# A change to a kernel

A Trainium2 kernel in Tile. Each change is traced through the code before it is run; then its result is given, and at the end why.

## The inputs

From the reference program:

~~~python
D_MODEL = 1024
BATCH = 1
SEQ = 512
DEPTH = 2
GRID_W = 64
CTX_LEN = 256
N_EVEN = (DEPTH + 1) // 2
N_ODD = DEPTH // 2
N_SUB = 3
D_FF = 2816
HEAD_DIM = 64
NA_HEADS = 12
NA_WIN_ROWS = 8
NA_WIN_COLS = 16
NA_QCOL_BLOCK = 16
NA_KCOL_BLOCK = 32
NA_W = NA_HEADS * HEAD_DIM
FNET_GROUPS = 4
FNET_GROUP_DIM = 64
FNET_W = FNET_GROUPS * FNET_GROUP_DIM
IN_EVEN = 3 * NA_W + FNET_W
MIX_EVEN = NA_W + FNET_W
GQA_Q_HEADS = 8
GQA_KV_HEADS = 2
GQA_Q_W = GQA_Q_HEADS * HEAD_DIM
GQA_KV_W = GQA_KV_HEADS * HEAD_DIM
SGU_GROUPS = 4
SGU_CHUNK = 128
SGU_GROUP_DIM = 128
SGU_W = SGU_GROUPS * SGU_GROUP_DIM
IN_ODD = GQA_Q_W + 2 * GQA_KV_W + 2 * SGU_W
MIX_ODD = GQA_Q_W + SGU_W
Q_BLOCK = 128
ROPE_THETA = 10000.0
EPS = 1e-6
NEG_INF = -1e30
kernel_name = "hybrid_natten_fnet_gqa_sgu_macaron_dit"
_drawn_inputs = setup_inputs
def setup_inputs(seed: int = 0) -> dict:
    key = jax.random.key(seed)
    ks = jax.random.split(key, 20)
    D = D_MODEL
    def nrm(k, shape, scale):
        return jax.random.normal(k, shape, jnp.float32) * scale
    return {
        "x": nrm(ks[0], (BATCH, SEQ, D), 1.0),
        "c": nrm(ks[1], (BATCH, D), 1.0),
        "ctx": nrm(ks[2], (BATCH, CTX_LEN, D), 1.0),
        "c_ctx": nrm(ks[3], (D,), 1.0),
        "norm_g": 1.0 + nrm(ks[4], (DEPTH, N_SUB, D), 0.02),
        "w_mod": nrm(ks[5], (DEPTH, D, N_SUB * 3 * D), 0.5 * D ** -0.5),
        "b_mod": nrm(ks[6], (DEPTH, N_SUB * 3 * D), 0.02),
        "ffn_w_gu": nrm(ks[7], (DEPTH, 2, D, 2 * D_FF), D ** -0.5),
        "ffn_w_down": nrm(ks[8], (DEPTH, 2, D_FF, D), D_FF ** -0.5),
        "w_in_ab": nrm(ks[9], (N_EVEN, D, IN_EVEN), D ** -0.5),
        "w_out_ab": nrm(ks[10], (N_EVEN, MIX_EVEN, D), MIX_EVEN ** -0.5),
        "qk_g_a": 1.0 + nrm(ks[11], (N_EVEN, 2, HEAD_DIM), 0.02),
        "rpb_a": nrm(ks[12], (N_EVEN, NA_HEADS, 2 * NA_WIN_ROWS - 1, 2 * NA_WIN_COLS - 1), 0.05),
        "w_in_cd": nrm(ks[13], (N_ODD, D, IN_ODD), D ** -0.5),
        "w_out_cd": nrm(ks[14], (N_ODD, MIX_ODD, D), MIX_ODD ** -0.5),
        "qk_g_d": 1.0 + nrm(ks[15], (N_ODD, 2, HEAD_DIM), 0.02),
        "v_g_c": 1.0 + nrm(ks[16], (N_ODD, SGU_W), 0.02),
        "w_s_c": nrm(ks[17], (N_ODD, SGU_GROUPS, SGU_CHUNK, SGU_CHUNK), SGU_CHUNK ** -0.5),
        "b_s_c": 1.0 + nrm(ks[18], (N_ODD, SGU_GROUPS, SGU_CHUNK), 0.02),
    }
def setup_inputs(seed=0):
    import zlib
    import numpy as np
    out = dict(_drawn_inputs(seed))
    spreads = {}
    factors = {'ctx': 2.768,
     'norm_g': 6.658,
     'qk_g_a': 8.0,
     'rpb_a': 26.195,
     'qk_g_d': 23.169,
     'v_g_c': 37.985,
     'b_s_c': 40.829}
    for name, (base, spread) in spreads.items():
        noise = np.random.default_rng([zlib.crc32(name.encode()), seed]).standard_normal(out[name].shape)
        drawn = base * np.exp(spread * noise) if base else spread * noise
        out[name] = __import__('jax').numpy.asarray(drawn.astype(out[name].dtype))
    for name, factor in factors.items():
        out[name] = (out[name] * factor).astype(out[name].dtype)
    return out
~~~

## The kernel

This version passes the check below. Parts that the changes do not touch are left out, as marked.

~~~python
import math
from contextlib import ExitStack
import concourse.bass as bass
import concourse.tile as tile
from concourse import mybir
from concourse._compat import with_exitstack
from concourse.masks import make_identity
F32 = mybir.dt.float32
F32R = mybir.dt.float32r
BF16 = mybir.dt.bfloat16
AF = mybir.ActivationFunctionType
ALU = mybir.AluOpType
AX = mybir.AxisListType
PSUM = bass.MemoryType.PSUM
DRAM = bass.MemoryType.DRAM
P = 128
D = 1024
KT = D // P
S = 512
# ... lines 20 to 30 stand in the diff
KEY0 = (0, 64, 192, 256)
LAT = (0, S)
CT = (S, CTX)
LA, LB = (0, 256), (256, 256)
@with_exitstack
def hybrid_backbone_kernel(ctx: ExitStack, tc: tile.TileContext, A: dict, out: bass.AP, stop=None):
    nc = tc.nc
    V, ACT, PE, POOL = nc.vector, nc.scalar, nc.tensor, nc.gpsimd
    const = ctx.enter_context(tc.tile_pool(name="const", bufs=1))
    big = ctx.enter_context(tc.tile_pool(name="big", bufs=1))
    sm = ctx.enter_context(tc.tile_pool(name="sm", bufs=2))
    wraw = ctx.enter_context(tc.tile_pool(name="wraw", bufs=2))
    pp = ctx.enter_context(tc.tile_pool(name="pp", bufs=4, space=PSUM))
    dram = ctx.enter_context(tc.tile_pool(name="dram", bufs=1, space=DRAM))
    def bank():
        return pp.tile([P, 512], F32, tag="ps", name="ps", bufs=4)
    def bank2():
        return pp.tile([P, 1024], F32, tag="pb", name="pb", bufs=2)
# ... lines 49 to 51 left out
    POOL.memset(ones, 1.0)
# ... lines 53 to 57 left out
    hh = big.tile([P, KT, T], F32R, tag="hh", name="hh")
    hl = big.tile([P, KT, T], F32R, tag="hl", name="hl")
    st = {"x": big.tile([P, KT, T], F32, tag="x", name="x")}
# ... lines 61 to 65 left out
    def load_constants():
        for l, name in enumerate(("ab", "cd")):
            g = const.tile([P, 2], F32, name="gq" + name)
            nc.gpsimd.dma_start(g, A["gqk_" + name])
            V.tensor_scalar(g[:, 0:1], g[:, 0:1], HD ** -0.5, None, ALU.mult)
            cst["g", l] = g
        cst["sel", 0] = const_r("sel_ab", [P, 2, 4])
        cst["bsel", 0] = const_r("bsel_ab", [36, 2, P])
        cst["sel", 1] = const_r("sel_cd", [P, 5, 10])
        cst["bsel", 1] = const_r("bsel_cd", [42, 5, P])
        cst["rot"] = const_r("rot", [P, P])
    def vec_index(col0):
        return 1 if col0 >= S else 0
    pending = []
    def pump(n=1):
        for _ in range(n):
            if pending:
                try:
                    next(pending[0])
                except StopIteration:
                    pending.pop(0)
    def drain():
        while pending:
            pump()
    def load_silc(mp):
        silc = mp.tile([P, 2, D], F32, tag="silc", name="silc", bufs=1)
# ... lines 92 to 106 stand in the diff
        for v in vecs:
            md = mod[:, l, v, m0 + k0:m0 + k1]
            V.tensor_tensor(md, md, bmod[:, l, m0 + k0:m0 + k1], op=ALU.add)
            if kind == 1:
                V.scalar_tensor_tensor(gsc[:, v, l * 3 + s, k0:k1], md, 1.0, ng[:, l * 3 + s, k0:k1], ALU.add, ALU.mult)
            if kind == 2:
                V.tensor_scalar(hgt[:, v, l * 3 + s, k0:k1], md, 0.5 if s != 1 else 1.0, None, ALU.mult)
# ... lines 114 to 123 stand in the diff
    def sqrt_table():
        d = sm.tile([P, 1], F32, tag="warm", name="warm")
        ACT.activation(d, ones[:, 0:1], AF.Sqrt)
    def rsqrt_newton(y, v, pool, shape, tag):
        t = pool.tile(shape, F32, tag=tag, name=tag)
        ACT.activation(y, v, AF.Sqrt)
        V.reciprocal(y, y)
        V.tensor_tensor(t, y, y, op=ALU.mult)
        V.tensor_tensor(t, t, v, op=ALU.mult)
        V.tensor_scalar(t, t, -0.5, 1.5, ALU.mult, ALU.add)
        V.tensor_tensor(y, y, t, op=ALU.mult)
    class Norm:
        def __init__(self, c0, n, l, s):
            self.c0, self.n, self.l, self.s = c0, n, l, s
            self.acc = sm.tile([P, 512], F32, tag="nacc", name="nacc", bufs=2)
        def add(self, kt):
            xs = st["x"][:, kt, self.c0:self.c0 + self.n]
            if kt == 0:
                ACT.activation(self.acc[:, :self.n], xs, AF.Square)
            else:
                sq = sm.tile([P, 512], F32, tag="t2", name="t2")
                ACT.activation(sq[:, :self.n], xs, AF.Square)
                V.tensor_tensor(self.acc[:, :self.n], self.acc[:, :self.n], sq[:, :self.n], op=ALU.add)
        def sums(self):
            nt = self.n // P
            ps = bank()
            for i in range(nt):
                PE.matmul(ps[:, i:i + 1], self.acc[:, i * P:(i + 1) * P], ones[:, 0:1], start=True, stop=True)
            ms = sm.tile([P, 4], F32, tag="ms", name="ms")
            V.tensor_scalar(ms[:, :nt], ps[:, :nt], 1.0 / D, EPS, ALU.mult, ALU.add)
            y = sm.tile([P, 4], F32, tag="ry", name="ry")
            rsqrt_newton(y[:, :nt], ms[:, :nt], sm, [P, nt], "rt")
            self.dg = sm.tile([P, 512], F32, tag="t2", name="t2")
            V.tensor_tensor(self.dg[:, :self.n].rearrange("p (a b) -> p a b", a=nt), ident[:, None, :].broadcast_to([P, nt, P]),
                            y[:, :nt, None].broadcast_to([P, nt, P]), op=ALU.mult)
        def spread(self):
            self.rb = bank()
            PE.matmul(self.rb[:, :self.n], ones, self.dg[:, :self.n], start=True, stop=True)
        def tile(self, kt):
            c0, n, l, s = self.c0, self.n, self.l, self.s
            v = vec_index(c0)
            t = sm.tile([P, 512], F32, tag="t2", name="t2")
            V.scalar_tensor_tensor(t[:, :n], st["x"][:, kt, c0:c0 + n], gsc[:, v, l * 3 + s, kt:kt + 1], self.rb[:, :n], ALU.mult, ALU.mult)
            sh = mod[:, l, v, s * 24 + kt:s * 24 + kt + 1]
            hi = hh[:, kt, c0:c0 + n]
            ACT.activation(hi, t[:, :n], AF.Identity, bias=sh)
            V.scalar_tensor_tensor(hl[:, kt, c0:c0 + n], t[:, :n], sh, hi, ALU.add, ALU.subtract)
        def steps(self, w0=1, w1=2):
            for _ in range(w0):
                yield
            self.sums()
            for _ in range(w1):
                yield
            self.spread()
            for kt in range(KT):
                self.tile(kt)
    def wsplit(pool, r, bufs, tag="w"):
        n = r.shape[-1]
        h = pool.tile([P, n], F32R, tag=tag + "h", name="wh", bufs=bufs)
        lo = pool.tile([P, n], F32R, tag=tag + "l", name="wl", bufs=bufs)
        ACT.copy(h, r)
        V.tensor_tensor(lo, r, h, op=ALU.subtract)
        return h, lo
    def wload(src, n=2048, parts=2):
        r = wraw.tile([P, 2048], F32, tag="wr", name="wr")
        nc.sync.dma_start(r[:, :n], src)
        return [r[:, i * n // parts:(i + 1) * n // parts] for i in range(parts)]
    def by_k(w, k=KT):
        h, lo = (a.rearrange("p (k c) -> p k c", k=k) for a in w)
        return [(h[:, i], lo[:, i]) for i in range(k)]
    def mm3(o, wh, wl, rh, rl, start, stop):
        PE.matmul(o, wh, rh, start=start, stop=False)
        PE.matmul(o, wh, rl, start=False, stop=False)
        PE.matmul(o, wl, rh, start=False, stop=stop)
    def mmh(o, w, kt, cs, c0, n, start, stop):
        mm3(o, w[kt][0][:, cs], w[kt][1][:, cs], hh[:, kt, c0:c0 + n], hl[:, kt, c0:c0 + n], start, stop)
# ... lines 200 to 334 stand in the diff
                ACT.copy(ah[:, :n_all], sg[:, :n_all])
                V.tensor_tensor(al[:, :n_all], sg[:, :n_all], ah[:, :n_all], op=ALU.subtract)
                return ah, al
            def activate(b, cb):
                sg = fp.tile([P, T], F32, tag="sg", name="sg", bufs=1)
                for c0, n, g, u in [(0, S, b[0], b[1])] + ([(S, CTX, cb[:, :CTX], cb[:, CTX:])] if with_ctx else []):
                    ACT.activation(sg[:, c0:c0 + n], g, AF.Silu)
                    V.tensor_tensor(sg[:, c0:c0 + n], sg[:, c0:c0 + n], u, op=ALU.mult)
                return finish(sg)
            def mmg(o, w, kt, c0, n, start, stop):
                mm3(o, w[0], w[1], hh[:, kt, c0:c0 + n], hl[:, kt, c0:c0 + n], start, stop)
            def gu_ctx(w):
                cb = bank()
                for j in range(2):
                    for kt in range(KT):
# ... lines 350 to 408 stand in the diff
                POOL.tensor_tensor(f3, a11, a21, op=ALU.subtract)
                POOL.tensor_tensor(a21, a21, a22, op=ALU.add)
                s1 = put(a21)
                POOL.tensor_tensor(a11, a21, a11, op=ALU.subtract)
                s2 = put(a11)
                POOL.tensor_tensor(a12, a12, a11, op=ALU.subtract)
                s4 = put(a12)
# ... lines 416 to 432 stand in the diff
                bb = bank2()
# ... lines 434 to 446 stand in the diff
                p7 = bank()[:, :nh]
                product(p7, s3, *tb[2])
                V.tensor_tensor(u2, p7, u2, op=ALU.add)
                V.tensor_tensor(x5, x5, u2, op=ALU.add)
                V.tensor_tensor(sg[:, H2], sg[:, H2], x5, op=ALU.mult)
                p4 = bank()[:, :nh]
                product(p4, w22, *tb[3])
# ... lines 454 to 469 stand in the diff
                def down(dt, w, c0, n):
                    po = bank()
                    for i in range(nf):
                        cs = slice(i * P, i * P + P)
                        mm3(po[:, :n], w[0][:, cs], w[1][:, cs], acts[i][0][:, c0:c0 + n], acts[i][1][:, c0:c0 + n], i == 0, i == nf - 1)
                    residual(po[:, :n], dt, c0, n, l, s)
                    pump()
                    if norms:
                        nm = norms[vec_index(c0)]
                        nm.add(dt)
                        if dt == KT - 1:
                            pending.append(nm.steps(2, 4) if c0 == 0 else nm.steps(1, 3))
                    elif last:
                        nc.sync.dma_start(out[:, dt], st["x"][:, dt, :S])
                ws = []
                order = [(b, q) for b in range(KT) for q in (LAT, CT)]
                if last:
                    order = [(b, q) for q in (LAT, CT) for b in range(KT)]
                for b, q in order:
# ... lines 489 to 497 stand in the diff
        nl = Norm(*LAT, 0, 0)
# ... lines 499 to 531 stand in the diff
            if kt == 3:
                nctx.sums()
            if kt == 4:
                nctx.spread()
            for k in ((), (), (), (), (0, 1), (2, 3), (4, 5), (6, 7))[kt]:
# ... lines 537 to 543 stand in the diff
            if c0 + w > width:
                continue
            o = rows[:sel.shape[-1], c0:c0 + w]
            sq = sm.tile([P, 512], F32, tag="nacc", name="nacc", bufs=2)
            ACT.activation(sq[:, :w], q[:, c0:c0 + w], AF.Square)
            sh = sm.tile([P, 512], F32R, tag="t2", name="sqh")
            sl = ap.tile([P, 512], F32R, tag="sql", name="sql", bufs=1)
            V.tensor_copy(sh[:, :w], sq[:, :w])
            V.tensor_tensor(sl[:, :w], sq[:, :w], sh[:, :w], op=ALU.subtract)
            PE.matmul(o, sel, sh[:, :w], start=f, stop=False)
            PE.matmul(o, sel, sl[:, :w], start=False, stop=e)
    def rows_inverse(ap, nrow, nrow_c, e, rows, rr):
        parts = []
        used = 0
        for c0, w, n in ((0, S, nrow), (S, CTX, nrow_c)):
            parts.append((c0, w, n, used, used + n * w // e))
            used += n * w // e
        rs = ap.tile([nrow, T], F32, tag="rows", name="rows", bufs=1)
        v = ap.tile([used, e], F32, tag="cv", name="cv", bufs=1)
        if nrow_c < nrow:
            POOL.memset(rs[:, S:], 0.0)
        for c0, w, n, p0, p1 in parts:
            V.tensor_scalar(rs[:n, c0:c0 + w], rows[:n, c0:c0 + w], 1.0 / HD, EPS, ALU.mult, ALU.add)
            nc.sync.dma_start(v[p0:p1], rs[:n, c0:c0 + w].rearrange("r (i e) -> r i e", e=e))
        y = ap.tile([used, e], F32, tag="cy", name="cy", bufs=1)
        rsqrt_newton(y, v, ap, [used, e], "ct")
        for c0, w, n, p0, p1 in parts:
# ... lines 571 to 577 left out
    def transpose(o, p, n):
        for c in range(n):
            PE.transpose(out=o[:, c * P:(c + 1) * P], in_=p[:, c * P:(c + 1) * P], identity=ident)
# ... lines 581 to 587 left out
    def weave(main, filler, share):
        done = 0.0
# ... lines 590 to 598 left out
        for _ in filler:
            pass
    def out_proj(att, wname, l, with_ctx, next_sub):
# ... lines 602 to 607 left out
        norms = [Norm(*q, *next_sub) for q in streams]
        lag = 3
        order = []
# ... lines 611 to 616 left out
        with tc.tile_pool(name="outp%d" % l, bufs=1, reuse_waits="tile") as op:
            ws = []
            for d, q in order:
# ... lines 620 to 622 left out
                po = bank()
# ... lines 624 to 630 left out
    def mixer_even():
        xd = dram.tile([P, KT, T], F32, name="xd")
        with tc.tile_pool(name="mix0", bufs=1, reuse_waits="tile") as mp:
            att = [None] * KT
            def k3(dt):
                return mp.tile([P, T], dt, tag="k3", name="k3", bufs=15)
            with tc.tile_pool(name="in0", bufs=1, reuse_waits="tile") as ip:
# ... lines 638 to 645 left out
                b2 = bank2()
# ... lines 647 to 651 left out
                drain()
# ... lines 653 to 671 left out
                def qk_norm(t):
                    rs = qk_raw[t]
                    rows = bank2()
# ... lines 675 to 708 left out
                for b in range(3):
                    b2 = bank2()
                    banks = [b2[:, :512], b2[:, 512:], bank()]
                    for hf, r in enumerate(wload(A["wv_ab"][b])):
                        w = split(r, 4)
                        for i in range(NTT):
                            o = banks[i // 2][:, (i % 2) * 256:(i % 2) * 256 + 256]
                            ts = slice(i * P, i * P + P)
                            for k in range(4):
                                kt = hf * 4 + k
                                first = hf == 0 and k == 0 and i % 2 == 0
# ... lines 720 to 726 left out
                drain()
# ... lines 728 to 731 left out
                def fourier():
                    cs_h, cs_l = wsplit(ip, wload(A["dft_c"], 256, 1)[0], 1, tag="dft")
                    fw = wload(A["wf_ab"])
                    for g in range(2):
# ... lines 736 to 747 left out
                        for i0 in (0, 3):
                            po = bank2()
# ... lines 750 to 776 left out
                fill = filler()
                def attention():
# ... lines 779 to 785 left out
                    def stage_s(u):
# ... lines 787 to 790 left out
                            keep[t] = (sm.tile([P, 512], F32, tag="nacc", name="al", bufs=2).rearrange("p (a b) -> p a b", a=4), ip.tile([P, 2, P], F32, tag="ac", name="ac", bufs=1))
# ... lines 792 to 796 left out
                            keep[t, a] = [ip.tile([P, 6], F32, tag="sums", name="sums", bufs=2), None, None]
                        sums = keep[t, a][0]
                        ps = bank()
                        s = sm.tile([P, 512], F32, tag="t2", name="t2")
# ... lines 801 to 880 left out
    def mixer_odd():
        with tc.tile_pool(name="mix1", bufs=1, reuse_waits="tile") as mp:
            att = [None] * KT
            def k2(dt):
                return mp.tile([P, S], dt, tag="k2", name="k2", bufs=16)
            with tc.tile_pool(name="in1", bufs=1, reuse_waits="tile") as ip:
# ... lines 887 to 892 left out
                b2 = bank2()
# ... lines 894 to 898 left out
                drain()
                raws = []
                rows = None
                for n in range(6):
# ... lines 903 to 920 left out
                    if n == 1:
                        val = ip.tile([P, NTT, P], F32, name="val")
                        rows = bank2()
# ... lines 924 to 939 left out
                bs = ip.tile([P, 4, P], F32, name="bs")
# ... lines 941 to 944 left out
                def qk_norm():
# ... lines 946 to 949 left out
                    for i, q in enumerate([ktile] + qt):
# ... lines 951 to 956 left out
                        th = ip.tile([P, S], F32R, tag="sqh", name="sqh", bufs=1)
                        tl = ip.tile([P, S], F32R, tag="sql", name="sql", bufs=1)
# ... lines 959 to 964 left out
                        t2 = sm.tile([P, S], F32, tag="nacc", name="nacc", bufs=2)
# ... lines 966 to 976 left out
                def sgu(g, tails):
                    ru, rs = wload(A["wus_cd"][g])
# ... lines 979 to 984 left out
                    u = sm.tile([P, S], F32, tag="t2", name="u")
                    ACT.activation(u, pu, AF.Gelu_apprx_tanh)
                    ws = split(rs)
# ... lines 988 to 992 left out
                    sv = sm.tile([P, S], F32, tag="t2", name="sv")
# ... lines 994 to 996 left out
                def sgu_tail(g, sv, u):
# ... lines 998 to 1001 left out
                    vt = sm.tile([P, 512], F32, tag="nacc", name="vt", bufs=2).rearrange("p (a b) -> p a b", a=4)
# ... lines 1003 to 1008 left out
                    vn = sm.tile([P, 512], F32, tag="nacc", name="vn", bufs=2).rearrange("p (a b) -> p a b", a=4)
# ... lines 1010 to 1013 left out
                    po = bank()
                    for n in range(4):
                        PE.matmul(po[:, n * P:(n + 1) * P], vn[:, n], wsT[:, g], start=True, stop=True)
                    m = sm.tile([P, 512], F32, tag="nacc", name="m", bufs=2).rearrange("p (a b) -> p a b", a=4)
# ... lines 1018 to 1032 left out
                def attention():
# ... lines 1034 to 1044 left out
                            keep[t, a] = [ip.tile([P, 4], F32, tag="sums", name="sums", bufs=2), None]
# ... lines 1046 to 1065 left out
                    def stage_p(u):
# ... lines 1067 to 1071 left out
                        sums, po = keep[t, a]
# ... lines 1073 to 1085 left out
                    for i in range(nu + 2):
# ... lines 1087 to 1089 left out
                        if i >= 2:
                            stage_p(units[i - 2])
                            if late:
                                stage_o(late.pop())
                            if units[i - 2][1:] == (1, 3):
                                late.append(units[i - 2][0])
# ... lines 1096 to 1099 left out
                    stage_o(late.pop())
                pending.append(qk_norm())
                tails = []
                for _ in sgu_all((0, 1), tails):
                    pump()
                drain()
                def filler():
                    yield from sgu_all((2, 3), tails)
                    while tails:
                        step(tails)
                        yield 0.5
                weave(attention(), filler(), 0.25)
            out_proj(att, "wout_cd", 1, False, (1, 2))
    LC = (0, 1)
    def dump(w):
# ... lines 1115 to 1138 stand in the diff
        return np.ascontiguousarray(a)
    def lat(a):
        return a.reshape(8, 8, 8, -1).transpose(1, 0, 2, 3).reshape(512, -1)
    def blocks(w, n):
        k, m = w.shape
        return c(w.reshape(k // 128, 128, m // n, n).transpose(2, 1, 0, 3).reshape(m // n, 128, -1))
    def pairs(b):
        m, p, n = b.shape
        return c(b.reshape(m // 2, 2, p, n).transpose(0, 2, 1, 3).reshape(m // 2, p, 2 * n))
    o = {}
    xt = np.concatenate([lat(i["x"][0]), i["ctx"][0]], axis=0).T
    o["xT"] = c(xt.reshape(8, 128, 768).transpose(1, 0, 2))
    o["cb"] = c(np.broadcast_to(np.stack([i["c"][0], i["c_ctx"]])[None], (128, 2, 1024)))
# ... lines 1152 to 1170 stand in the diff
    o["wqk_ab"] = c(qk.transpose(3, 2, 0, 1, 4).reshape(6, 128, 2048))
    wv = wi[:, 1536:2304].reshape(2, 4, 128, 3, 256)
    o["wv_ab"] = c(wv.transpose(3, 2, 0, 1, 4).reshape(3, 128, 2048))
    o["wf_ab"] = pairs(blocks(wi[:, 2304:], 128))[0]
    o["wout_ab"] = pairs(blocks(i["w_out_ab"][0], 128))
    o["gqk_ab"] = c(np.concatenate([i["qk_g_a"][0], i["qk_g_a"][0]], axis=1).T)
    sel = np.zeros((128, 2, 4), np.float32)
    for a in range(2):
        for h in range(2):
            sel[h * 64:h * 64 + 64, a, 2 * a + h] = 1
    o["sel_ab"] = sel
# ... lines 1182 to 1186 left out
    for n, j in enumerate((0, 1, 3)):
        qcol = (16 * j + np.arange(2)[:, None, None] * 8 + c8[None, None, :] + 0 * r8[None, :, None]).reshape(-1)
        qrow = (0 * np.arange(2)[:, None, None] + 0 * c8[None, None, :] + r8[None, :, None]).reshape(-1)
        k0 = (0, 8, 24, 32)[j]
        kcol = (k0 + np.arange(4)[:, None, None] * 8 + c8[None, None, :] + 0 * r8[None, :, None]).reshape(-1)
        krow = (0 * np.arange(4)[:, None, None] + 0 * c8[None, None, :] + r8[None, :, None]).reshape(-1)
# ... lines 1193 to 1202 left out
    cs = np.zeros((128, 256))
# ... lines 1204 to 1216 left out
    order = [h for t in range(4) for h in (t, t + 4)]
# ... lines 1218 to 1249 left out
def kernel(stop=None, **inputs):
# ... lines 1251 to 1265 left out
~~~

## The check

Each version is built for the chip and then run in the instruction-level simulator with its race detector on. The run must end, and the outputs must be finite and agree with the reference within bounds. A version can fail by a data race, a semaphore race, a deadlock, NaN or inf, wrong values, a read of memory that it has not written, or a refusal by the build. The simulator fills memory that was never written with NaN and refuses most reads of bytes that still belong to an earlier tile. Tile gives a tile its slot at its first write; tiles of one tag take their slots in the order in which the code first writes them, while other ready work may be reordered; a deadlock over slots is found when the kernel is built.

## Change 1, to the kernel above

~~~diff
--- before.py
+++ after.py
@@ -20,11 +20,9 @@
 CTX = 256
 T = S + CTX
 NTT = T // P
-CHUNKS = (4, 4, 4, 4, 2, 4)
-CHUNKS_S = (3, 3, 3, 3, 3, 3, 2, 2)
-NSLOT = 8
+CHUNKS = (3, 3, 3, 3, 3, 3, 2, 2)
 NACT = 3
-NDIRECT = 4
+NDIRECT = (6, 3, 3, 3)
 HD = 64
 EPS = 1e-6
 NA = 768
@@ -92,15 +90,13 @@
         nc.sync.dma_start(silc, A["cb"])
         ACT.activation(silc, silc, AF.Silu)
         return silc
-    def mod_tile(mp, silc, l, m, vecs):
-        w = mp.tile([P, D], F32, tag="wm", name="wm", bufs=3)
-        nc.sync.dma_start(w, A["wmod"][l, m])
+    def mod_row(w, silc, l, m, vecs):
         for v in vecs:
             if v == 1:
                 POOL.tensor_tensor(w, w, silc[:, v], op=ALU.mult)
                 ACT.activation(w, w, AF.Copy, accum_out=mod[:, l, v, m:m + 1])
                 continue
-            junk = mp.tile([P, D], BF16, tag="junk", name="junk", bufs=1)
+            junk = sm.tile([P, D], BF16, tag="t2", name="junk")
             V.tensor_tensor_reduce(junk, w, silc[:, v], 1.0, 0.0, ALU.mult, ALU.add, mod[:, l, v, m:m + 1])
     def mod_finish(l, s, kind, vecs, k0=0, k1=8):
         m0 = s * 24 + kind * 8
@@ -114,10 +110,14 @@
     def mod_jobs(items):
         jobs = []
         for (l, s, kind, vecs) in items:
-            for kt in range(8):
-                def job(mp, silc, l=l, s=s, kind=kind, vecs=vecs, kt=kt):
-                    mod_tile(mp, silc, l, s * 24 + kind * 8 + kt, vecs)
-                    if kt == 7:
+            for kt in range(0, 8, 2):
+                def job(silc, l=l, s=s, kind=kind, vecs=vecs, kt=kt):
+                    m = s * 24 + kind * 8 + kt
+                    w = wraw.tile([P, 2, D], F32, tag="wr", name="wm")
+                    nc.sync.dma_start(w, A["wmod"][l, m:m + 2].rearrange("m p d -> p m d"))
+                    for i in range(2):
+                        mod_row(w[:, i], silc, l, m + i, vecs)
+                    if kt == 6:
                         mod_finish(l, s, kind, vecs)
                 jobs.append(job)
         return jobs
@@ -200,135 +200,41 @@
     def residual(ps_ap, dt, c0, n, l, s):
         xs = st["x"][:, dt, c0:c0 + n]
         V.scalar_tensor_tensor(xs, ps_ap, hgt[:, vec_index(c0), l * 3 + s, dt:dt + 1], xs, ALU.mult, ALU.add)
-    GATE, UP = slice(0, P), slice(P, 2 * P)
     def ffn(l, f, with_ctx, jobs=(), next_sub=None, opening=False):
         s = 0 if f == 0 else 2
         fi = l * 2 + f
         jobs = list(jobs)
         n_all = T if with_ctx else S
-        with tc.tile_pool(name=f"ffn{fi}", bufs=2, reuse_waits="tile") as fp:
-            def load_gu(ft):
-                return sum((by_k(wsplit(fp, r, 6), 4) for r in wload(A["wgu"][fi, ft])), [])
-            def activate(b, cb):
-                sg = fp.tile([P, T], F32, tag="sg", name="sg", bufs=1)
-                for c0, n, g, u in [(0, S, b[0], b[1])] + ([(S, CTX, cb[:, :CTX], cb[:, CTX:])] if with_ctx else []):
-                    ACT.activation(sg[:, c0:c0 + n], g, AF.Silu)
-                    V.tensor_tensor(sg[:, c0:c0 + n], sg[:, c0:c0 + n], u, op=ALU.mult)
-                ah = fp.tile([P, T], F32R, tag="ah", name="ah", bufs=4)
-                al = fp.tile([P, T], F32R, tag="al", name="al", bufs=4)
-                ACT.copy(ah[:, :n_all], sg[:, :n_all])
-                V.tensor_tensor(al[:, :n_all], sg[:, :n_all], ah[:, :n_all], op=ALU.subtract)
-                return ah, al
-            def gu_ctx(w):
-                cb = bank()
-                for o, cs in ((cb[:, :CTX], GATE), (cb[:, CTX:], UP)):
-                    for kt in range(KT):
-                        mmh(o, w, kt, cs, S, CTX, kt == 0 and cs is GATE, kt == KT - 1 and cs is UP)
-                return cb
-            def gu(ft):
-                w = load_gu(ft)
-                b2 = bank2()
-                b = (b2[:, :512], b2[:, 512:])
-                for o, cs in zip(b, (GATE, UP)):
-                    for kt in range(KT):
-                        mmh(o, w, kt, cs, 0, S, kt == 0, kt == KT - 1)
-                return activate(b, gu_ctx(w) if with_ctx else None)
-            def lead(ws, each=None):
-                b2 = [bank2(), bank2()]
-                bs = [(b[:, :512], b[:, 512:]) for b in b2] + [(bank(), bank())]
-                parts = [LAT] if with_ctx else [LA, LB]
-                for i, (c0, n) in enumerate(parts):
-                    for kt in range(KT):
-                        if each is not None:
-                            each(kt)
-                        for w, b in zip(ws, bs):
-                            for o, cs in zip(b, (GATE, UP)):
-                                mmh(o[:, c0:c0 + n], w, kt, cs, c0, n, kt == 0 and i == 0, kt == KT - 1 and i == len(parts) - 1)
-                        pump()
-                drain()
-                return [activate(b, gu_ctx(w) if with_ctx else None) for w, b in zip(ws, bs)]
-            acts0 = []
-            silc = None
-            if opening:
-                acts0 = start_up(fp, lead)
-            else:
-                acts0 = lead([load_gu(ft) for ft in range(3)])
-            if opening:
-                load_constants()
-            if jobs:
-                silc = load_silc(fp)
-            per = max(8, -(-len(jobs) // 15))
-            def some_jobs():
-                for _ in range(per):
-                    if jobs:
-                        jobs.pop(0)(fp, silc)
-            ft = len(acts0)
-            queue = list(acts0)
-            for ci, nf in enumerate(CHUNKS):
-                while len(queue) < nf:
-                    queue.append(gu(ft))
-                    ft += 1
-                    some_jobs()
-                acts, queue = queue[:nf], queue[nf:]
-                last = ci == len(CHUNKS) - 1
-                norms = {}
-                if last and next_sub is not None:
-                    sqrt_table()
-                    norms = {0: Norm(*LAT, *next_sub), 1: Norm(*CT, *next_sub)}
-                def down(blk, w, c0, n):
-                    wh, wl = w
-                    for j in range(2):
-                        po = bank()
-                        for i in range(nf):
-                            cs = slice(i * 256 + j * P, i * 256 + j * P + P)
-                            mm3(po[:, :n], wh[:, cs], wl[:, cs], acts[i][0][:, c0:c0 + n], acts[i][1][:, c0:c0 + n], i == 0, i == nf - 1)
-                        dt = blk * 2 + j
-                        residual(po[:, :n], dt, c0, n, l, s)
-                        pump()
-                        if norms:
-                            nm = norms[vec_index(c0)]
-                            nm.add(dt)
-                            if dt == KT - 1:
-                                pending.append(nm.steps(2, 4) if c0 == 0 else nm.steps(1, 3))
-                        elif last:
-                            nc.sync.dma_start(out[:, dt], st["x"][:, dt, :S])
-                ws = []
-                order = [(b, q) for b in range(4) for q in (LAT, CT)]
-                if last:
-                    order = [(b, q) for q in (LAT, CT) for b in range(4)]
-                for b, q in order:
-                    if q is CT and not with_ctx:
-                        continue
-                    if q is LAT and b % 2 == 0:
-                        ws += [wsplit(fp, r, 6) for r in wload(A["wdn%d" % ci][fi, b // 2], 512 * nf)]
-                    down(b, ws[b], *q)
-            while jobs:
-                jobs.pop(0)(fp, silc)
-    def ffn_s(l, f, with_ctx, next_sub=None):
-        s = 0 if f == 0 else 2
-        fi = l * 2 + f
-        n_all = T if with_ctx else S
         nh = n_all // 2
         H1, H2 = slice(0, nh), slice(nh, n_all)
         TOP, BOT = slice(0, 4), slice(4, 8)
-        with tc.tile_pool(name=f"ffn{fi}", bufs=2, reuse_waits="tile") as fp:
+        nslot = 6 if jobs else 8
+        with tc.tile_pool(name=f"ffn{fi}", bufs=1, reuse_waits="tile") as fp:
             def slot():
-                return (fp.tile([P, 512], F32R, tag="wh", name="wh", bufs=NSLOT), fp.tile([P, 512], F32R, tag="wl", name="wl", bufs=NSLOT))
-            def put(src):
-                h, lo = slot()
+                return (fp.tile([P, 512], F32R, tag="wh", name="wh", bufs=nslot), fp.tile([P, 512], F32R, tag="wl", name="wl", bufs=nslot))
+            def tt(dt=F32R):
+                return fp.tile([P, 4 * nh], dt, tag="tt", name="tt", bufs=8)
+            def lead_slots():
+                ws = [slot() for _ in range(nslot)]
+                per = 4 * nh // 512
+                parts = []
+                for _ in range(-(-2 * (12 - nslot) // per)):
+                    t = tt()
+                    parts += [t[:, i * 512:(i + 1) * 512] for i in range(per)]
+                ws += [(parts[2 * i], parts[2 * i + 1]) for i in range(12 - nslot)]
+                return [ws[4 * i:4 * i + 4] for i in range(3)]
+            def fill(w, src, eng=V):
+                h, lo = w
                 n = src.shape[-1]
                 ACT.copy(h[:, :n], src)
-                V.tensor_tensor(lo[:, :n], src, h[:, :n], op=ALU.subtract)
-                return h, lo
+                eng.tensor_tensor(lo[:, :n], src, h[:, :n], op=ALU.subtract)
+                return w
+            def put(src):
+                return fill(slot(), src)
             def k4(w):
                 return [tuple(a.rearrange("p (k c) -> p k c", k=4)[:, i] for a in w) for i in range(4)]
-            def load_gu(*fts):
-                rs = [wload(A["wgs"][fi - 1, ft], 2048, 4) for ft in fts]
-                ws = [[] for _ in fts]
-                for i in (0, 2):
-                    for r, w in zip(rs, ws):
-                        w += list(zip(k4(put(r[i])), k4(put(r[i + 1]))))
-                return ws
+            def lead_k(w):
+                return [tuple(tuple(a[:, (kt % 2) * 256 + j * P:(kt % 2) * 256 + j * P + P] for a in w[kt // 2]) for j in range(2)) for kt in range(KT)]
             def finish(sg):
                 ah = fp.tile([P, T], F32R, tag="ah", name="ah", bufs=NACT)
                 al = fp.tile([P, T], F32R, tag="al", name="al", bufs=NACT)
@@ -350,59 +256,61 @@
                         mmg(cb[:, j * CTX:(j + 1) * CTX], w[kt][j], kt, S, CTX, kt == 0 and j == 0, kt == KT - 1 and j == 1)
                 return cb
             def gu(ft):
-                w, = load_gu(ft)
+                g0, u0, g1, u1 = (k4(put(a)) for a in wload(A["wgs"][fi, ft - 3], 2048, 4))
+                w = list(zip(g0 + g1, u0 + u1))
                 b2 = bank2()
                 b = (b2[:, :512], b2[:, 512:])
                 for j in range(2):
                     for kt in range(KT):
                         mmg(b[j], w[kt][j], kt, 0, S, kt == 0, kt == KT - 1)
                     pump()
-                r = activate(b, gu_ctx(w) if with_ctx else None)
-                pump()
-                return r
-            def lead(ws):
-                bs = [(b[:, :512], b[:, 512:]) for b in (bank2(), bank2())]
+                return activate(b, gu_ctx(w) if with_ctx else None)
+            def lead(ws, each=None):
+                bs = [(b[:, :512], b[:, 512:]) for b in (bank2(), bank2())] + [(bank(), bank())]
                 parts = [LAT] if with_ctx else [LA, LB]
                 for i, (c0, n) in enumerate(parts):
                     for kt in range(KT):
+                        if each is not None:
+                            each(kt)
                         for w, b in zip(ws, bs):
                             for j in range(2):
                                 mmg(b[j][:, c0:c0 + n], w[kt][j], kt, c0, n, kt == 0 and i == 0, kt == KT - 1 and i == len(parts) - 1)
                         pump()
                 drain()
-                return [activate(b, gu_ctx(w) if with_ctx else None) for w, b in zip(ws, bs)]
+                return [activate(b, gu_ctx(w) if with_ctx else None) for w, b in list(zip(ws, bs))[::-1]][::-1]
             tb = []
             def combos():
-                th = [fp.tile([P, 4, nh], F32R, name="th%d" % i, bufs=1) for i in range(4)]
-                tl = [fp.tile([P, 4, nh], F32R, name="tl%d" % i, bufs=1) for i in range(4)]
-                tb.extend(zip(th, tl))
                 def tmp(tag):
                     return sm.tile([P, 512], F32, tag=tag, name="tsum", bufs=2)[:, :nh]
                 def done(i, k, t):
-                    ACT.copy(th[i][:, k], t)
-                    V.tensor_tensor(tl[i][:, k], t, th[i][:, k], op=ALU.subtract)
+                    ACT.copy(tb[i][0][:, k], t)
+                    V.tensor_tensor(tb[i][1][:, k], t, tb[i][0][:, k], op=ALU.subtract)
+                def sums(e, o, first, *terms):
+                    op = ALU.subtract
+                    e.tensor_tensor(o, first[0], terms[0][0], op=op)
+                    e.tensor_tensor(o, o, terms[0][1], op=op)
+                    e.tensor_tensor(o, o, first[1], op=ALU.add)
+                for _ in range(4):
+                    tb.append(tuple(tt().rearrange("p (k c) -> p k c", k=4) for _ in range(2)))
+                bl = [[[(hh[:, kt, q], hl[:, kt, q]) for q in (H1, H2)] for kt in (k, k + 4)] for k in range(4)]
                 for k in range(4):
-                    b11, b12, b21, b22 = ((hh[:, kt, q], hl[:, kt, q]) for kt in (k, k + 4) for q in (H1, H2))
+                    (b11, b12), (b21, b22) = bl[k]
                     a = tmp("nacc")
-                    V.tensor_tensor(a, b12[0], b11[0], op=ALU.subtract)
-                    V.tensor_tensor(a, a, b11[1], op=ALU.subtract)
-                    V.tensor_tensor(a, a, b12[1], op=ALU.add)
+                    sums(V, a, b12, b11)
+                    done(0, k, a)
                     b = tmp("t2")
                     V.tensor_tensor(b, b22[0], a, op=ALU.subtract)
-                    done(0, k, a)
                     V.tensor_tensor(b, b, b22[1], op=ALU.add)
-                    a = tmp("nacc")
-                    V.tensor_tensor(a, b, b21[0], op=ALU.subtract)
                     done(1, k, b)
-                    V.tensor_tensor(a, a, b21[1], op=ALU.subtract)
-                    done(3, k, a)
                     b = tmp("t2")
-                    POOL.tensor_tensor(b, b22[0], b12[0], op=ALU.subtract)
-                    POOL.tensor_tensor(b, b, b12[1], op=ALU.subtract)
-                    POOL.tensor_tensor(b, b, b22[1], op=ALU.add)
+                    sums(POOL, b, b22, b12)
                     done(2, k, b)
+                for k in range(4):
+                    b = tmp("nacc")
+                    sums(POOL, b, [x[:, k] for x in tb[1]], bl[k][1][0])
+                    done(3, k, b)
             def gu_w(ft):
-                a11, a21, a12, a22 = wload(A["wgs"][fi - 1, ft], 2048, 4)
+                a11, a21, a12, a22 = wload(A["wgs"][fi, ft - 3], 2048, 4)
                 w11 = put(a11)
                 w12 = put(a12)
                 f3 = fp.tile([P, 512], F32, tag="s3", name="s3", bufs=1)
@@ -416,17 +324,16 @@
                 s3 = put(f3)
                 w22 = put(a22)
                 def product(o, w, bh, bl):
-                    wk = k4(w)
-                    for k in range(4):
-                        mm3(o, wk[k][0], wk[k][1], bh[:, k], bl[:, k], k == 0, k == 3)
-                def tmp():
-                    return sm.tile([P, 512], F32, tag="nacc", name="u", bufs=2)[:, :nh]
+                    for k, wk in enumerate(k4(w)):
+                        mm3(o, wk[0], wk[1], bh[:, k], bl[:, k], k == 0, k == 3)
+                def tmp(tag):
+                    return sm.tile([P, 512], F32, tag=tag, name="u", bufs=2)[:, :nh]
                 ba = bank2()
                 p1, p2 = ba[:, :nh], ba[:, 512:512 + nh]
                 product(p1, w11, hh[:, TOP, H1], hl[:, TOP, H1])
                 product(p2, w12, hh[:, BOT, H1], hl[:, BOT, H1])
                 sg = fp.tile([P, T], F32, tag="sg", name="sg", bufs=1)
-                x1 = sm.tile([P, 512], F32, tag="t2", name="x1")[:, :nh]
+                x1 = tmp("t2")
                 ACT.copy(x1, p1)
                 V.tensor_tensor(sg[:, H1], p2, x1, op=ALU.add)
                 ACT.activation(sg[:, H1], sg[:, H1], AF.Silu)
@@ -434,13 +341,13 @@
                 p5, p6 = bb[:, :nh], bb[:, 512:512 + nh]
                 product(p5, s1, *tb[0])
                 product(p6, s2, *tb[1])
-                u2 = tmp()
+                u2 = tmp("nacc")
                 V.tensor_tensor(u2, p6, x1, op=ALU.add)
-                x5 = sm.tile([P, 512], F32, tag="t2", name="x5")[:, :nh]
+                x5 = tmp("t2")
                 ACT.copy(x5, p5)
                 p3 = bank()[:, :nh]
                 product(p3, s4, hh[:, BOT, H2], hl[:, BOT, H2])
-                u4 = tmp()
+                u4 = tmp("nacc")
                 V.tensor_tensor(u4, u2, x5, op=ALU.add)
                 V.tensor_tensor(sg[:, H2], p3, u4, op=ALU.add)
                 ACT.activation(sg[:, H2], sg[:, H2], AF.Silu)
@@ -454,16 +361,40 @@
                 V.tensor_tensor(u2, u2, p4, op=ALU.subtract)
                 V.tensor_tensor(sg[:, H1], sg[:, H1], u2, op=ALU.mult)
                 return finish(sg)
-            queue = lead(load_gu(0, 1))
-            combos()
-            ft = 2
-            for ci, nf in enumerate(CHUNKS_S):
+            silc = load_silc(fp) if jobs else None
+            ws = lead_slots()
+            if opening:
+                queue = start_up(tt, silc, ws, lead_k, fill, lead)
+                load_constants()
+            else:
+                for i in range(3):
+                    r = wload(A["wgl"][fi, i], 2048, 4)
+                    for w, a in zip(ws[i], r):
+                        fill(w, a)
+                queue = lead([lead_k(w) for w in ws])
+            ndirect = NDIRECT[fi]
+            if ndirect == 3:
+                combos()
+            ft = 3
+            def some_jobs(n):
+                for _ in range(n):
+                    if jobs:
+                        jobs.pop(0)(silc)
+            if opening:
+                some_jobs(4)
+            per = -(-len(jobs) // 16)
+            for ci, nf in enumerate(CHUNKS):
                 while len(queue) < nf:
-                    queue.append((gu if ft < NDIRECT else gu_w)(ft))
+                    queue.append((gu if ft < ndirect else gu_w)(ft))
                     ft += 1
+                    if ft == ndirect:
+                        combos()
+                    some_jobs(per)
                 acts, queue = queue[:nf], queue[nf:]
-                last = ci == len(CHUNKS_S) - 1
+                last = ci == len(CHUNKS) - 1
                 norms = {}
+                if last:
+                    some_jobs(len(jobs))
                 if last and next_sub is not None:
                     sqrt_table()
                     norms = {0: Norm(*LAT, *next_sub), 1: Norm(*CT, *next_sub)}
@@ -489,9 +420,9 @@
                     if q is CT and not with_ctx:
                         continue
                     if q is LAT and b % 4 == 0:
-                        ws += [put(r) for r in wload(A["wds%d" % ci][fi - 1, b // 4], 512 * nf, 4)]
+                        ws += [put(r) for r in wload(A["wdn%d" % ci][fi, b // 4], 512 * nf, 4)]
                     down(b, ws[b], *q)
-    def start_up(fp, lead):
+    def start_up(tt, silc, slots, lead_k, fill, lead):
         x = st["x"]
         nc.sync.dma_start(ng, A["ng"])
         nc.sync.dma_start(bmod, A["bmod"])
@@ -499,33 +430,25 @@
         for kt in range(KT):
             nc.sync.dma_start(x[:, kt, :S], A["xT"][:, kt, :S])
             nl.add(kt)
-        silc = load_silc(fp)
         sqrt_table()
         for kt in range(KT):
             nc.sync.dma_start(x[:, kt, S:], A["xT"][:, kt, S:])
         nl.sums()
         nl.spread()
-        nw = 3
-        ws = []
-        for _ in range(nw):
-            w = []
-            for _ in range(2):
-                w += by_k([fp.tile([P, 1024], F32R, tag="w" + q, name="w0", bufs=6) for q in "hl"], 4)
-            ws.append(w)
         nctx = Norm(*CT, 0, 0)
         def each(kt):
             for kind in (1, 0):
-                mod_tile(fp, silc, 0, kind * 8 + kt, (0, 1))
+                m = kind * 8 + kt
+                w = tt(F32)[:, :D]
+                nc.sync.dma_start(w, A["wmod"][0, m])
+                mod_row(w, silc, 0, m, (0, 1))
                 mod_finish(0, 0, kind, (0,), kt, kt + 1)
             r = wraw.tile([P, 2048], F32, tag="wr", name="wr")
-            for i in range(nw):
-                nc.sync.dma_start(r[:, i * 256:(i + 1) * 256], A["wgu"][0, i, :, kt * 256:(kt + 1) * 256])
+            for i in range(3):
+                nc.sync.dma_start(r[:, i * 256:(i + 1) * 256], A["wgl"][0, i, :, kt * 256:(kt + 1) * 256])
             nl.tile(kt)
-            for i in range(nw):
-                ri = r[:, i * 256:(i + 1) * 256]
-                h, lo = ws[i][kt]
-                ACT.copy(h, ri)
-                (POOL if i == 0 else V).tensor_tensor(lo, ri, h, op=ALU.subtract)
+            for i in range(3):
+                fill([a[:, (kt % 2) * 256:(kt % 2) * 256 + 256] for a in slots[i][kt // 2]], r[:, i * 256:(i + 1) * 256], POOL if i == 0 else V)
             if kt == 2:
                 for k in range(KT):
                     nctx.add(k)
@@ -537,7 +460,7 @@
                 for kind in (1, 0):
                     mod_finish(0, 0, kind, (1,), k, k + 1)
                 nctx.tile(k)
-        return lead(ws, each)
+        return lead([lead_k(w) for w in slots], each)
     FULL = slice(0, P)
     def head_rms(ap, q, sel, width, rows, first, last):
         for (c0, w), f, e in zip((LAT, CT), first, last):
@@ -1115,24 +1038,23 @@
         drain()
         for kt in range(KT):
             nc.sync.dma_start(out[:, kt, :w], st["x"][:, kt, :w])
-    ffn(0, 0, True, mod_jobs([(0, 0, 2, LC)] + [(0, s, k, LC) for s in (1, 2) for k in (1, 0, 2)]
-                             + [(1, 0, k, LC) for k in (1, 0, 2)] + [(1, 1, k, LC) for k in (1, 0)] + [(1, 1, 2, (0,))]
-                             + [(1, 2, k, (0,)) for k in (1, 0, 2)]), (0, 1), opening=True)
+    ffn(0, 0, True, mod_jobs([(0, 0, 2, LC)] + [(0, s, k, LC) for s in (1, 2) for k in (1, 0, 2)]), (0, 1), opening=True)
     if stop == "ffn0":
         return dump(T)
     mixer_even()
     if stop == "mix0":
         return dump(T)
-    ffn_s(0, 1, True, (1, 0))
+    ffn(0, 1, True, mod_jobs([(1, 0, k, LC) for k in (1, 0, 2)] + [(1, 1, k, LC) for k in (1, 0)] + [(1, 1, 2, (0,))]
+                             + [(1, 2, k, (0,)) for k in (1, 0, 2)]), (1, 0))
     if stop == "ffn1":
         return dump(T)
-    ffn_s(1, 0, True, (1, 1))
+    ffn(1, 0, True, (), (1, 1))
     if stop == "ffn2":
         return dump(T)
     mixer_odd()
     if stop == "mix1":
         return dump(S)
-    ffn_s(1, 1, False)
+    ffn(1, 1, False)
 def _layout(i):
     import numpy as np
     def c(a):
@@ -1152,19 +1074,13 @@
     o["ng"] = c(i["norm_g"].reshape(6, 8, 128).transpose(2, 0, 1))
     o["wmod"] = c(i["w_mod"].transpose(0, 2, 1).reshape(2, 3, 3, 8, 128, 1024).reshape(2, 72, 128, 1024))
     o["bmod"] = c(i["b_mod"].reshape(2, 72, 128).transpose(2, 0, 1))
-    gu = i["ffn_w_gu"].reshape(4, 8, 128, 2, 22, 128)
-    o["wgu"] = c(gu[:1].transpose(0, 4, 2, 1, 3, 5).reshape(1, 22, 128, 2048))
-    gus = i["ffn_w_gu"][:, :].reshape(4, 2, 4, 128, 2, 22, 128)[1:]
-    o["wgs"] = c(gus.transpose(0, 5, 3, 1, 4, 2, 6).reshape(3, 22, 128, 2048))
-    dn = i["ffn_w_down"].reshape(4, 22, 128, 4, 256)
+    gu = i["ffn_w_gu"].reshape(4, 2, 4, 128, 2, 22, 128)
+    o["wgl"] = c(gu[..., :3, :].transpose(0, 5, 3, 1, 2, 4, 6).reshape(4, 3, 128, 2048))
+    o["wgs"] = c(gu[..., 3:, :].transpose(0, 5, 3, 1, 4, 2, 6).reshape(4, 19, 128, 2048))
+    dn = i["ffn_w_down"].reshape(4, 22, 128, 2, 4, 128)
     f0 = 0
     for k, nf in enumerate(CHUNKS):
-        o["wdn%d" % k] = c(dn[:1, f0:f0 + nf].reshape(1, nf, 128, 2, 2, 256).transpose(0, 3, 2, 4, 1, 5).reshape(1, 2, 128, nf * 512))
-        f0 += nf
-    f0 = 0
-    for k, nf in enumerate(CHUNKS_S):
-        d2 = dn[1:, f0:f0 + nf].reshape(3, nf, 128, 2, 4, 128)
-        o["wds%d" % k] = c(d2.transpose(0, 3, 2, 4, 1, 5).reshape(3, 2, 128, nf * 512))
+        o["wdn%d" % k] = c(dn[:, f0:f0 + nf].transpose(0, 3, 2, 4, 1, 5).reshape(4, 2, 128, nf * 512))
         f0 += nf
     wi = i["w_in_ab"][0]
     qk = np.stack([wi[:, :768], wi[:, 768:1536]], 0).reshape(2, 8, 128, 6, 128)
~~~

### Trace

1. The hunks in order.
   - Constants: one `CHUNKS` (sum 22), `NDIRECT = (6, 3, 3, 3)`, and `NSLOT` goes.
   - `mod_tile` becomes `mod_row` on a passed tile; `junk` moves to `sm` tag `t2`.
   - `mod_jobs` takes two rows at a time through `wraw` tag `wr`.
   - The two ffn functions merge into `ffn`. Tags `wh`/`wl` get `nslot = 6 if jobs else 8`, a new tag `tt` has 8 slots, and there are `lead_slots`, `fill` and `lead_k`.
   - `lead` takes three weight sets and activates in reverse; `combos` is reordered over `tt`.
   - `gu_w` reads `wgs` at `ft - 3`; a job schedule is added around the chunk loop.
   - `down` weights come from `wdn` for every ffn.
   - `start_up` uses `tt` and `wgl`; call sites split the jobs between ffn0 and ffn1; the layout builds `wgl`, `wgs` and `wdn`.

2. Layout. `wgl` transposes (fi, half, k4, p, gu, ft, c) to fi, ft, p, half, k4, gu, c, so the column is kt·256 + gu·128 + c. `lead_k` reads `w[kt // 2]` at `(kt % 2) * 256 + j * P`, the same place. `wgs` gives parts half0 gate, half0 up, half1 gate, half1 up, which is what `g0, u0, g1, u1` and `a11, a21, a12, a22` unpack. The index `ft - 3` runs 0..18 of 19. `wdn` is fi, half, p, 4, f, c; a part is nf·128 columns, and `down` slices `i * P`. Values and shapes agree.

3. Jobs. `w` is [P, 2, D] float32, 8 KiB, equal to the `wr` slot of 2048 floats. Rows m and m+1 come from `wmod[l, m:m+2]` rearranged to p m d. The last pair, kt = 6, covers row 7 before `mod_finish`. For `vecs` (0, 1), vector 0 reads `w` before POOL overwrites it in place for vector 1; Tile tracks that dependency. POOL operands are all in SBUF. ffn0's jobs finish before its last chunk through `some_jobs(len(jobs))`, and the layer 1 gates are needed first after ffn1, where they are now computed. This holds.

4. Space. Per partition, the old `ffn_s` pool held 32 KiB of `wh`/`wl`, 48 of `th`/`tl`, 18 of `ah`/`al`, 3 of `sg` and 2 of `s3`: 103 KiB. New with jobs: 24 + 48 (`tt`, 8 × 1536 × 4 B) + 18 + 3 + 2 + 8 (`silc`) = 103 KiB. New without jobs: 32 + 48 + 18 + 3 + 2 = 103 KiB. `junk` at 2 KiB equals the `t2` slot. The peak does not grow over the version that built, so no refusal for space comes from this.

5. `lead_slots`, with ctx and six slots: `per` = 1536 // 512 = 3, and twelve parts need 4 `tt` tiles. Sets 0..5 are real slots and 6..11 are parts. Without ctx, `per` = 2 and eight parts need 4 tiles. In `start_up`, sixteen `w = tt(F32)[:, :D]` tiles rotate beside four long-lived ones. Could they starve? Eight slots less four leaves four, and each `w` is freed once its row is reduced; slots come from a free pool. No starvation follows.

6. PSUM in `lead`: two `pb` tiles and two `ps` tiles are held. At kt = 3 `nctx.sums` takes a third `ps` beside `nl.rb`, four in all, and its bank is read out before `spread`. After the drain, the reversed activation frees the single banks first, and `gu_ctx` has `ps` slots available. Four suffice.

7. `combos`: at ft = 6 for ffn0, else straight after `lead`, eight `tt` tiles replace the lead parts, whose last readers are the lead matmuls and `gu_ctx`, all earlier. `sums` computes first − terms with both parts of each: `b22 − b12`, and T3 = T1 − b21. `done(3)` reads `tb[1]` after it is written. The same four combinations come out.

8. `gu_w` with `nslot = 6`: it puts w11, w12, s1, s2, s4, s3 and w22, seven slots. Does the seventh stall for ever? Its copy waits for the first slot, w11, released by `product(p1, w11, ...)`. That product needs only w11, `hh`, `hl` and a `pb` bank freed by the previous unit's readers. Nothing in it depends on w22, so the wait ends.

9. Down weights in a middle chunk. The order is `[(b, q) for b in range(KT) for q in (LAT, CT)]`; four puts at b = 0, each used for LAT then CT at once, then four more at b = 4. The second group takes two free slots, and the rest as b = 0 and 1 finish. Live sets stay within six.

10. Down weights in the last chunk (ci = 7). The code is `if last: order = [(b, q) for q in (LAT, CT) for b in range(KT)]`. Loads happen at `if q is LAT and b % 4 == 0`: b = 0 puts ws[0..3], b = 4 puts ws[4..7]. Then CT runs b = 0..7 with the same `ws[b]`. Both ffn0 and ffn1 have ctx and jobs. So ws[0] is read last by `down(0, ws[0], CT)`, after all eight LAT blocks, and all eight pairs are live together. The old code had `NSLOT = 8` here, and the old ffn0 had four pairs in six slots.

11. Does `nslot` really equal 6 there? It is set at the top, `nslot = 6 if jobs else 8`, while `jobs` is still the full list; later pops do not change it. The seventh put, ws[6], thus waits for one of ws[0..5]. The earliest release is that of ws[0], after the CT matmuls of block 0.

12. Could those CT matmuls be scheduled earlier, since ws[0] and the activations are ready? Each `down` begins with `po = bank()`, tag `ps`. Tiles of one tag get their first writes in code order, so the CT block 0 `po` comes after the LAT block 6 and 7 `po` tiles. The first write of the LAT block 6 `po` is a matmul reading `ws[6]`. So ws[6] waits for ws[0]'s release, that release waits for CT block 0, CT block 0 waits for the LAT block 6 bank, and that bank's write waits for ws[6]. The cycle closes, and no other release of a `wh` slot exists: the `gu_w` slots are already counted as free.

13. Remaining places. ffn2 and ffn3 have no jobs, so eight slots, which exactly fit the last chunk; ffn3 skips CT. `ah`/`al` with three slots match chunks of at most 3. How lines 1251 to 1265 declare the new names `wgl` and `wdn` is left out and cannot be judged.

14. Weighing: steps 10 to 12 give a slot cycle in ffn0's last chunk, on every schedule, found when the kernel is built and before any value is computed. Nothing earlier showed a refusal. The forecast is a deadlock over the `wh`/`wl` slots.

Verdict before the run: it deadlocks (chance of passing: 4 in 100).

### Result

The version deadlocked.

~~~text
DeadlockException: Deadlock detected!
Tile wr_5669 (needed by I-5670, InstDMACopy from kernel.py::189) is waiting for a slot of tag 'wr' (without tag= or offset=, a tile's tag is its name) of pool 'wraw' (bufs=2); all of that tag's slots are held by wr_5452, wr_5659.
Tile wh_5462 (needed by I-5464, InstTensorCopy from kernel.py::229) is waiting for a slot of tag 'wh' (without tag= or offset=, a tile's tag is its name) of pool 'ffn0' (bufs=6); all of that tag's slots are held by wh_5394, wh_5398, wh_5402, wh_5406, wh_5454, wh_5458.
If the tiles on a line above must be live at the same time, raise bufs= for their tag or give some of them another tag.
  line 1174, in kernel: with tile.TileContext(nc, schedule_with_timeline_sim=True) as tc:
~~~

## Trying a fix

Steps 10 to 12 found this fault. Tile `wh_5462` is the seventh `put`, `ws[6]`; the six holders, `wh_5394` to `wh_5458`, are `ws[0]` to `ws[5]` in pool `ffn0`. `wr_5452` is the second load, still unread. Blocks 256 columns wide can share 512-column slots.

~~~diff
--- before.py
+++ after.py
@@ -421,5 +421,8 @@
                         continue
                     if q is LAT and b % 4 == 0:
-                        ws += [put(r) for r in wload(A["wdn%d" % ci][fi, b // 4], 512 * nf, 4)]
+                        parts = 2 if last else 4
+                        for r in wload(A["wdn%d" % ci][fi, b // 4], 512 * nf, parts):
+                            w = put(r)
+                            ws += [tuple(a[:, i * nf * P:(i + 1) * nf * P] for a in w) for i in range(4 // parts)]
                     down(b, ws[b], *q)
     def start_up(tt, silc, slots, lead_k, fill, lead):
~~~

The last chunk has `nf` = 2, so two blocks of 256 columns fill one slot exactly; eight blocks take four of six pairs, in `ffn1` as well as `ffn0`. No put waits for a CT block, so the cycle is gone. Space is unchanged and the column order is kept. The remaining risk is a fault in the later ffn calls, which the deadlock hid; the trace found none. Chance of passing: 77 in 100.

The patched version passed the check.

The run confirms that the deadlock is gone and that later calls build and agree in value; the patched version was not run on a chip. The patch cures the fault and adds no order for its own sake, but blocks sharing a slot are released together. "still unread" is false: `ws[4]` and `ws[5]` already came from that load. "No put waits for a CT block" holds only within the last chunk; middle chunks do wait.

## Why change 1 failed

Tiles of one tag are first written in code order, so the CT pass, whose `po` tiles share tag `ps` with those of the LAT pass, cannot write its first block until every LAT `po` has had its first write. The same LAT-then-CT order stood in the passing kernel: `NSLOT = 8` protected `ffn_s`, and the old ffn0 kept four pairs in six slots.

On a chip. The build stops while the instructions are being ordered, so no program exists and nothing reaches a chip.

The trace in hindsight. The forecast was right, and steps 10 to 12 decided it.

One detail of step 7 is wrong but harmless: `done(3, k, b)` does not read `tb[1]`; the `sums` call just before it does, and that read does come after the write. Two more slips are harmless. Step 3 credits `some_jobs(len(jobs))`, but after `some_jobs(4)` the 24 jobs left in ffn0 go two per unit and are gone after 12 of the 19 units, so that call finds none. Step 13 calls `wdn` a new name, but the old `_layout` already built `wdn0` to `wdn5`; only `wgl`, `wdn6` and `wdn7` are new.

The failing build tested no values. The patched version passed, so the doubts of steps 5 and 6 about `tt` and the banks came to nothing, the layout and combinations of steps 2 and 7 give values within the bounds, and the declarations that step 13 left unjudged serve the new names.

To carry over. When a change lowers or shares `bufs` for a tag, count the tiles live together under each loop order that uses it; where a second pass rereads every tile, check whether the first pass can finish before any slot is released.
